# A change to a kernel

A Trainium2 kernel in Tile for eight cores. Each change is traced through the code before it is run; then its result is given, and at the end why.

## The inputs

From the reference program:

~~~python
D_MODEL = 1024
BATCH = 1
SEQ = 1024
DEPTH = 1
CHUNK = 64
HEAD_DIM = 64
RWKV_WIDTH = D_MODEL // 2
RWKV_HEADS = RWKV_WIDTH // HEAD_DIM
SC_WIDTH = D_MODEL // 4
SC_KERNEL = 3
CF_WIDTH = D_MODEL // 4
CF_KERNEL = 31
MIX_WIDTH = RWKV_WIDTH + SC_WIDTH + CF_WIDTH
IN_WIDTH = 3 * RWKV_WIDTH + 3 * SC_WIDTH + 2 * CF_WIDTH
DECAY_RANK = 64
ICLR_RANK = 64
GATE_RANK = 128
FFN_HIDDEN = ((8 * D_MODEL + 3 * 256 - 1) // (3 * 256)) * 256
NORM_EPS = 1e-6
LN_EPS = 1e-5
GN_EPS = 64e-5
kernel_name = "hymba_rwkv7_shortconv_conformer_trunk"
_drawn_inputs = setup_float32
def setup_float32(seed: int = 0) -> dict:
    key = jax.random.key(0)
    ks = iter(jax.random.split(key, 40))
    nrm = lambda shape, s: jax.random.normal(next(ks), shape, jnp.float32) * s
    unif = lambda shape: jax.random.uniform(next(ks), shape, jnp.float32)
    L = DEPTH
    return {
        "x": nrm((BATCH, SEQ, D_MODEL), 1.0),
        "w_in": nrm((L, D_MODEL, IN_WIDTH), D_MODEL ** -0.5),
        "mu_rkv": unif((L, 3 * RWKV_WIDTH)),
        "mu_wag": unif((L, 3, D_MODEL)),
        "w0": nrm((L, RWKV_WIDTH), 0.5),
        "w1": nrm((L, D_MODEL, DECAY_RANK), D_MODEL ** -0.5),
        "w2": nrm((L, DECAY_RANK, RWKV_WIDTH), 0.5 * DECAY_RANK ** -0.5),
        "a0": nrm((L, RWKV_WIDTH), 0.5),
        "a1": nrm((L, D_MODEL, ICLR_RANK), D_MODEL ** -0.5),
        "a2": nrm((L, ICLR_RANK, RWKV_WIDTH), 0.5 * ICLR_RANK ** -0.5),
        "g1": nrm((L, D_MODEL, GATE_RANK), D_MODEL ** -0.5),
        "g2": nrm((L, GATE_RANK, RWKV_WIDTH), GATE_RANK ** -0.5),
        "k_k": 0.85 + nrm((L, RWKV_WIDTH), 0.05),
        "k_a": 1.0 + nrm((L, RWKV_WIDTH), 0.05),
        "r_k": nrm((L, RWKV_HEADS, HEAD_DIM), 0.1),
        "lnx_g": 1.0 + nrm((L, RWKV_WIDTH), 0.05),
        "lnx_b": nrm((L, RWKV_WIDTH), 0.01),
        "sc_conv_w": nrm((L, SC_KERNEL, SC_WIDTH), SC_KERNEL ** -0.5),
        "cf_conv_w": nrm((L, CF_KERNEL, CF_WIDTH), CF_KERNEL ** -0.5),
        "cf_conv_b": nrm((L, CF_WIDTH), 0.01),
        "cf_ln_g": 1.0 + nrm((L, CF_WIDTH), 0.05),
        "cf_ln_b": nrm((L, CF_WIDTH), 0.01),
        "w_o": nrm((L, MIX_WIDTH, D_MODEL), MIX_WIDTH ** -0.5),
        "w_gate": nrm((L, D_MODEL, FFN_HIDDEN), D_MODEL ** -0.5),
        "w_up": nrm((L, D_MODEL, FFN_HIDDEN), D_MODEL ** -0.5),
        "w_down": nrm((L, FFN_HIDDEN, D_MODEL), FFN_HIDDEN ** -0.5),
        "pre_mix_g": 1.0 + nrm((L, D_MODEL), 0.05),
        "post_mix_g": 1.0 + nrm((L, D_MODEL), 0.05),
        "pre_ffn_g": 1.0 + nrm((L, D_MODEL), 0.05),
        "post_ffn_g": 1.0 + nrm((L, D_MODEL), 0.05),
    }
def setup_float32(seed=0):
    import zlib
    import numpy as np
    out = dict(_drawn_inputs(seed))
    spreads = {}
    factors = {'k_k': 64.0,
     'lnx_b': 21.553,
     'cf_conv_b': 7.924,
     'cf_ln_g': 2.705,
     'cf_ln_b': 22.234,
     'w1': 3.142,
     'w2': 3.128,
     'k_a': 3.255,
     'lnx_g': 4.107}
    for name, (base, spread) in spreads.items():
        noise = np.random.default_rng([zlib.crc32(name.encode()), seed]).standard_normal(out[name].shape)
        drawn = base * np.exp(spread * noise) if base else spread * noise
        out[name] = __import__('jax').numpy.asarray(drawn.astype(out[name].dtype))
    for name, factor in factors.items():
        out[name] = (out[name] * factor).astype(out[name].dtype)
    return out
def setup_inputs():
    return {k: jnp.asarray(v).astype(jnp.bfloat16) for k, v in setup_float32(0).items()}
~~~

## The kernel

This version passes the check below. Parts that the changes do not touch are left out, as marked.

~~~python
import numpy as np
import ml_dtypes
from concourse import mybir
from concourse.libnrt import PhysicalAddress, get_dma_mask_from_physical
from concourse.libnrt_rust import logical_to_physical_core_id
import concourse.bass as bass
AF = mybir.ActivationFunctionType
ALU = mybir.AluOpType
BF = mybir.dt.bfloat16
F32 = mybir.dt.float32
AX = mybir.AxisListType
G8 = [list(range(8))]
C8 = ("core_a", "core_b", "hbm")
def input_shard_spec():
    return {
        "w0": (None, C8),
        "a0": (None, C8),
        "k_k": (None, C8),
        "k_a": (None, C8),
        "lnx_g": (None, C8),
        "lnx_b": (None, C8),
        "r_k": (None, C8, None),
# ... lines 23 to 48 left out
    for bs in (16, 32, 64):
# ... lines 50 to 59 left out
def kernel(tc, ins, outs):
    nc = tc.nc
    V, S, PE, PL, SP = nc.vector, nc.scalar, nc.tensor, nc.gpsimd, nc.sync
# ... lines 63 to 69 left out
    pers = tc.alloc_tile_pool(name="pers", bufs=1)
    rw = tc.alloc_tile_pool(name="rw", bufs=1)
    early = tc.alloc_tile_pool(name="early", bufs=1, side="right")
    conv = tc.alloc_tile_pool(name="conv", bufs=1, side="right")
    ps = tc.alloc_tile_pool(name="ps", bufs=6, space=bass.MemoryType.PSUM)
    ps2 = tc.alloc_tile_pool(name="ps2", bufs=2, space=bass.MemoryType.PSUM)
    def T(pool, shape, dt, name, **k):
        return pool.tile(shape, dt, name=name, **k)
    def bank(name):
        return ps.tile([128, 512], F32, name=name, tag="b")
    def bank2(name):
        return ps2.tile([128, 512], F32, name=name, tag="cp")
    def bank2b(name):
        return ps2.tile([128, 1024], BF, name=name, tag="cp")
    def bankb(name):
        return ps.tile([128, 1024], BF, name=name, tag="b")
    ct = T(pers, [128, tab.shape[1]], BF, "ct")
    def cst(n):
        a, b = off[n]
        return ct[:, a:b]
# ... lines 90 to 114 left out
    w0z = T(pers, [128, 64], BF, "w0z")
    wg2 = T(pers, [128, 64], BF, "wg2")
    V.memset(wz2[:], 0.0)
    V.memset(wa2[:], 0.0)
    V.memset(w0z[:], 0.0)
    wrkv = T(early, [128, 8, 192], BF, "wrkv")
    for i in (1, 2, 0):
        SP.dma_start(out=wrkv[:, :, i * 64:(i + 1) * 64],
                     in_=w_in[:, bass.ds(pid * 64 + 512 * i, 64)].rearrange("(p a) n -> p a n", a=8))
    SP.dma_start(out=r2[0:3, 0:64], in_=ins["mu_rkv"][0].rearrange("(q c) -> q c", q=3)[:, bass.ds(pid * 64, 64)])
    SP.dma_start(out=wz2[0:64, :], in_=ins["w2"][0])
    SP.dma_start(out=wa2[64:128, :], in_=ins["a2"][0])
    SP.dma_start(out=w0z[0:1, :], in_=ins["w0"][0].unsqueeze(0))
# ... lines 128 to 132 left out
    def load_r1():
        return [
            PL.dma_start(out=r1[32:40, :], in_=ins["pre_ffn_g"][0].rearrange("(a p) -> a p", p=128)),
            PL.dma_start(out=r1[40:46, :], in_=ins["sc_conv_w"][0].rearrange("k (a p) -> (k a) p", p=128)),
            PL.dma_start(out=r1[46:108, :], in_=ins["cf_conv_w"][0].rearrange("k (a p) -> (k a) p", p=128)),
            PL.dma_start(out=r1[108:110, :], in_=ins["cf_conv_b"][0].rearrange("(a p) -> a p", p=128)),
            PL.dma_start(out=r1[110:112, :], in_=ins["cf_ln_g"][0].rearrange("(a p) -> a p", p=128)),
            PL.dma_start(out=r1[112:114, :], in_=ins["cf_ln_b"][0].rearrange("(a p) -> a p", p=128)),
        ]
# ... lines 142 to 145 left out
    def load_wo():
        l_ = [SP.dma_start(out=wo[:, b, :],
                           in_=ins["w_o"][0][0:512, :].rearrange("(R b p) n -> b R p n", b=4, p=16)[b]) for b in range(4)]
        l_ += [SP.dma_start(out=wo[:, 4 + 2 * b:6 + 2 * b, :],
                            in_=ins["w_o"][0][512 + 256 * b:768 + 256 * b, :].rearrange("(a p) n -> p a n", p=128))
               for b in range(2)]
        l_.append(SP.dma_start(out=gpo[:], in_=ins["post_mix_g"][0].partition_broadcast(128)))
        l_.append(SP.dma_start(out=gpf[:], in_=ins["post_ffn_g"][0].partition_broadcast(128)))
        return l_
    def load_wsc(i):
        return SP.dma_start(out=wsc[:, :, i * 256:(i + 1) * 256],
                            in_=w_in[:, 1536 + i * 256:1536 + (i + 1) * 256].rearrange("(p a) n -> p a n", a=8))
    OG = [(1, 2, 0, 512), (1, 2, 512, 1024), (4, 6, 0, 512), (2, 4, 0, 256), (6, 8, 0, 256), (4, 6, 512, 1024),
          (2, 4, 256, 640), (6, 8, 256, 640), (2, 4, 640, 1024), (6, 8, 640, 1024)]
    HB = [(i * 512, min(2816, (i + 1) * 512)) for i in range(6)]
    def const1(v, name):
        t_ = T(pers, [128, 1], F32, name)
        V.memset(t_[:], v)
        return t_[:]
# ... lines 165 to 170 left out
    def sigmoid(dst, src, shape, name, bias=0.0, pool=rw, scale=-1.0):
        e_ = T(pool, shape, F32, name + "_e")
        S.activation(out=e_[:], in_=src, func=AF.Exp, scale=scale, bias=bias)
        S.activation(out=e_[:], in_=e_[:], func=AF.Ln, bias=1.0)
        S.activation(out=dst, in_=e_[:], func=AF.Exp, scale=-1.0)
# ... lines 176 to 194 left out
    rkv = [T(rw, [128, 4, 128], BF, n) for n in ("r_eo", "k_eo", "v_eo")]
# ... lines 196 to 201 left out
    ET = mybir.EngineType
    def after(d_, name):
        tc.add_manual_dep(d_.ins, name, mybir.DependencyInfo(mybir.DependencyClass.Sync, mybir.DependencyReason.DATA))
# ... lines 205 to 214 left out
    def heat(n):
        for _ in range(n):
            PE.matmul(wb[:], lhsT=zt[:, 0:128], rhs=zt[:], start=True, stop=True)
    heat(10)
    S.activation(out=junk[:, 0:512], in_=xo[:, 0:512], func=AF.Square, accum_out=sso[:, 0:1])
    V.scalar_tensor_tensor(out=jv[:], in0=xo[:, 512:1024], scalar=1.0, in1=xo[:, 512:1024], op0=ALU.mult, op1=ALU.mult,
                           accum_out=ssd[:, 0:1])
    V.tensor_tensor(out=sso[:, 0:1], in0=sso[:, 0:1], in1=ssd[:, 0:1], op=ALU.add)
    V.tensor_copy(out=gf[:], in_=gT)
    V.tensor_copy(out=muf[:], in_=pTb[:, 0:24])
# ... lines 225 to 227 left out
    V.scalar_tensor_tensor(out=gl[:], in0=xl[:], scalar=1.0, in1=xl[:], op0=ALU.mult, op1=ALU.mult, accum_out=sl_[:])
    V.tensor_copy(out=sl2[:], in_=sl_[:])
# ... lines 230 to 234 left out
    V.tensor_scalar(out=dgo[:], in0=idn, scalar1=rso[:, 0:1], scalar2=None, op0=ALU.mult)
# ... lines 236 to 238 left out
    V.scalar_tensor_tensor(out=gl[:], in0=xl[:], scalar=flag[:], in1=gT, op0=ALU.mult, op1=ALU.mult)
    V.tensor_scalar(out=hs[:, :, 1:2], in0=gl[:].unsqueeze(2), scalar1=rl[:], scalar2=None, op0=ALU.mult)
    for n, (a0_, a1_) in enumerate(((0, 2), (4, 6), (6, 8))):
        V.tensor_tensor(out=hs[:, a0_:a1_, 2:130],
                        in0=hb[a0_ // 4][:, (a0_ % 4) * 128:(a0_ % 4 + 2) * 128].rearrange("p (a t) -> p a t", a=2),
                        in1=gT[:, a0_:a1_].unsqueeze(2).to_broadcast([128, 2, 128]), op=ALU.mult)
# ... lines 245 to 248 left out
    def send(c):
        inc = cc.remote_dma_broadcast_einops(hg[c][:].rearrange("p r a t -> p r (a t)"),
                                             hs[:, 2 * c:2 * c + 2, :].rearrange("p a t -> p (a t)"),
                                             remote_sem=cc.sems[c], repeat="R p c -> S p R c")
        cc.wait_inc(cc.sems[c], inc, acquire=[hg[c][:]])
# ... lines 254 to 256 left out
    for d_ in load_r1():
        tc.add_manual_dep(d_.ins, trig_h, mybir.DependencyInfo(mybir.DependencyClass.NoSync, mybir.DependencyReason.DATA))
    pjb = {}
    def proj_mm(q, h, c):
        if c == 0:
            pjb[q, h] = bank("pj%d%d" % (q, h))
        b_ = pjb[q, h]
        for a_ in range(2):
            a = 2 * c + a_
            for p in range(2):
                rhs = hg[c][:].rearrange("p (h i q) a t -> p h q i a t", h=2, q=2)[:, h, p, :, a_, 1:130]
                PE.matmul(b_[p * 64:(p + 1) * 64, 0:258].rearrange("p (c t) -> p c t", t=129),
                          lhsT=wrkv[:, a, q * 64:(q + 1) * 64], rhs=rhs, start=(a == 0), stop=(a == 7))
    def proj_ev(q, h):
        pm = rw.tile([128, 2, 129], BF, name="pm", tag="pm", bufs=2)
        src = pjb[q, h][:, 0:258].rearrange("p (c t) -> p c t", t=129)
        if q == 0:
            S.activation(out=pm[:], in_=src, func=AF.Copy, scale=mu_q[q])
        else:
            V.tensor_scalar(out=pm[:], in0=src, scalar1=mu_q[q], scalar2=None, op0=ALU.mult)
        V.scalar_tensor_tensor(out=rkv[q][:, 2 * h:2 * h + 2, :], in0=src[:, :, 1:129], scalar=omu[q],
                               in1=pm[:, :, 0:128], op0=ALU.mult, op1=ALU.add)
    r_, k_, v_ = [t_[:].rearrange("p i t -> p (i t)") for t_ in rkv]
    def EO(name, dt=BF):
        t_ = T(rw, [128, 512], dt, name)
        return t_
    def eo3(t_):
        return t_.rearrange("p (i t) -> p i t", i=4)
    def lora2(rhs_j, w_, name, mk):
        b2 = mk(name)
        for p in range(2):
            PE.matmul(b2[p * 64:(p + 1) * 64, :].rearrange("p (i t) -> p i t", i=4), lhsT=w_[:],
                      rhs=lall[:, :, rhs_j, :].rearrange("p (i q) t -> p q i t", q=2)[:, p], start=True, stop=True)
        return b2
    def to_tok(src3, name):
        b2 = bankb("tt" + name)
        for i in range(4):
            PE.transpose(b2[:, i * 128:(i + 1) * 128], src3[:, i, :], idn)
        return b2
    def diag(eng, j):
        return eng.tensor_scalar(out=dg[:, j, :], in0=idn, scalar1=pT[:, 40 + j:41 + j], scalar2=1.0, op0=ALU.mult, op1=ALU.mult)
# ... lines 298 to 303 left out
    cu = T(rw, [128, 2, 128], BF, "cu")
    xq = T(rw, [128, 2, 128], BF, "xq")
    rc = T(rw, [128, 128], F32, "rc")
    cst_ = {}
    def v3c(b2, n):
        return b2[:, 0:2 * n].rearrange("p (c t) -> p c t", c=2)
    def proj(i, cbs=(0, 1)):
        if 0 in cbs:
            cst_[i] = bank2("sc%d" % i)
        b2 = cst_[i]
        for cb_ in cbs:
            for a in range(8):
                PE.matmul(b2[:, cb_ * 160:(cb_ + 1) * 160], lhsT=wsc[:, a, i * 256 + cb_ * 128:i * 256 + cb_ * 128 + 128],
                          rhs=hTo[:, a, :], start=(a == 0), stop=(a == 7))
        return v3c(b2, 160)
    def conv_a():
        S.activation(out=sgc_e[:], in_=sgc_e[:], func=AF.Ln, bias=1.0)
        S.activation(out=sgc_e[:], in_=sgc_e[:], func=AF.Exp, scale=-1.0)
    def conv_b():
        V.tensor_tensor(out=uc[:], in0=v3c(cst_[3], 160), in1=sgc_e[:], op=ALU.mult)
    def conv_c():
        S.copy(out=us[:], in_=proj(2))
    def conv_e():
        V.tensor_tensor(out=us[:], in0=v3c(cst_[1], 160), in1=us[:], op=ALU.mult)
    def conv_g():
        S.copy(out=gbs[:], in_=v3c(cst_[0], 160)[:, :, 32:160])
    def conv_h():
        b2 = bank2("cvs")
        for cb_ in range(2):
            for k in range(3):
                PE.matmul(b2[:, cb_ * 128:(cb_ + 1) * 128], lhsT=dg[:, k * 2 + cb_, :], rhs=us[:, cb_, 30 + k:158 + k],
                          start=(k == 0), stop=(k == 2))
        V.tensor_tensor(out=scT[:], in0=v3c(b2, 128), in1=gbs[:], op=ALU.mult)
    cvl = [(cb_, k) for cb_ in range(2) for k in range(31)]
    def conv_i(n):
        if "cvc" not in cst_:
            cst_["cvc"] = bank2("cvc")
        for _ in range(n):
            if not cvl:
                return
            cb_, k = cvl.pop(0)
            PE.matmul(cst_["cvc"][:, cb_ * 128:(cb_ + 1) * 128], lhsT=dg[:, 6 + k * 2 + cb_, :], rhs=uc[:, cb_, 2 + k:130 + k],
                      start=(k == 0), stop=(k == 30))
    def conv_j():
        for cb_ in range(2):
            S.activation(out=cu[:, cb_, :], in_=cst_["cvc"][:, cb_ * 128:(cb_ + 1) * 128], func=AF.Identity,
                         bias=pT[:, 108 + cb_:109 + cb_])
    def conv_mean(src, name):
        b2 = bank(name)
        for cb_ in range(2):
            PE.matmul(b2[:, 0:128], lhsT=cst("mean"), rhs=src[:, cb_, :], start=(cb_ == 0), stop=(cb_ == 1))
        return b2
    def conv_k(b2):
        V.tensor_tensor(out=xc[:], in0=cu[:], in1=b2[:, 0:128].unsqueeze(1).to_broadcast([128, 2, 128]), op=ALU.subtract)
        S.activation(out=xq[:], in_=xc[:], func=AF.Square)
    def conv_l(b2):
        S.activation(out=rc[:], in_=b2[:, 0:128], func=AF.Ln, bias=eps_ln)
        S.activation(out=rc[:], in_=rc[:], func=AF.Exp, scale=-0.5)
    def conv_m():
        PL.tensor_tensor(out=xc[:], in0=xc[:], in1=rc[:].unsqueeze(1).to_broadcast([128, 2, 128]), op=ALU.mult)
    def conv_n1():
        for cb_ in range(2):
            S.activation(out=xc[:, cb_, :], in_=xc[:, cb_, :], func=AF.Identity, scale=pT[:, 110 + cb_:111 + cb_],
                         bias=pT[:, 112 + cb_:113 + cb_])
    def conv_n2():
        S.activation(out=sl_e[:], in_=xc[:], func=AF.Exp, scale=-1.0)
        S.activation(out=sl_e[:], in_=sl_e[:], func=AF.Ln, bias=1.0)
        S.activation(out=sl_e[:], in_=sl_e[:], func=AF.Exp, scale=-1.0)
    def conv_o():
        V.tensor_tensor(out=cfT[:], in0=xc[:], in1=sl_e[:], op=ALU.mult)
    kp = EO("kp")
    sq, tk, aE2, Bt, k2, Kt = EO("sq"), EO("tk"), EO("aE2"), EO("Bt"), EO("k2"), EO("Kt")
    E1, E2, E3, aa, gg = EO("E1"), EO("E2"), EO("E3"), EO("aa"), EO("gg")
    ri = EO("ri", F32)
    ze = T(rw, [128, 512], F32, "ze")
    ae = T(rw, [128, 512], F32, "ae")
# ... lines 380 to 383 left out
    AR = T(rw, [128, 4, 256], BF, "AR")
# ... lines 385 to 388 left out
    V.tensor_tensor(out=dhT[:], in0=hs[:, :, 1:129], in1=hs[:, :, 2:130], op=ALU.subtract)
    V.tensor_tensor(out=ww1[:], in0=ww[:], in1=pTb[:, 0:8].unsqueeze(2).to_broadcast([128, 8, 64]), op=ALU.mult)
    V.tensor_tensor(out=wa1[:], in0=wa[:], in1=pTb[:, 8:16].unsqueeze(2).to_broadcast([128, 8, 64]), op=ALU.mult)
    lh, lg_ps = bank2("lh"), bank("lg")
    for a in range(8):
        PE.matmul(lg_ps[:, 0:128], lhsT=wg1[:, a, :], rhs=hs[:, a, 2:130], start=(a == 0), stop=False)
# ... lines 395 to 402 left out
    V.tensor_copy(out=r2[:, 64:128], in_=r2[:, 0:64])
    PE.transpose(b1[:, 128:144], r2[:], idn[0:16, 0:16])
    V.tensor_copy(out=p2[:], in_=b1[:, 128:144])
    mu_q = [p2[:, i:i + 1] for i in range(3)]
    a0_, kk_, ka_, rk_, lg_, lb_ = [p2[:, i:i + 1] for i in (4, 5, 6, 7, 8, 9)]
    for i in range(3):
        V.tensor_scalar(out=p3[:, i:i + 1], in0=mu_q[i], scalar1=-1.0, scalar2=1.0, op0=ALU.mult, op1=ALU.add)
    V.tensor_scalar(out=p3[:, 3:4], in0=a0_, scalar1=-1.0, scalar2=None, op0=ALU.mult)
    V.tensor_scalar(out=p3[:, 4:5], in0=kk_, scalar1=-1.0, scalar2=None, op0=ALU.mult)
    V.tensor_scalar(out=p3[:, 5:6], in0=ka_, scalar1=-1.0, scalar2=1.0, op0=ALU.mult, op1=ALU.add)
    omu = [p3[:, i:i + 1] for i in range(3)]
    na0, nkk, omka = p3[:, 3:4], p3[:, 4:5], p3[:, 5:6]
    sigmoid(tw[:], lh[0:64, 0:128], [64, 128], "tw", pool=early, scale=-2.0)
    sigmoid(lsend[:, 1, :], lg_ps[:, 0:128], [128, 128], "tg", pool=early)
    V.tensor_copy(out=lsend[64:128, 0, :], in_=lh[64:128, 0:128])
    V.tensor_scalar(out=lsend[0:64, 0, :], in0=tw[:], scalar1=2.0, scalar2=-1.0, op0=ALU.mult, op1=ALU.add)
    inc = cc.remote_dma_broadcast_einops(lall[:].rearrange("p r j c -> p r (j c)"),
                                         lsend[:].rearrange("p j c -> p (j c)"),
# ... lines 421 to 428 left out
    after(SP.dma_start(out=ct[:, 642:], in_=tab_d[:, 642:]), trig_a)
# ... lines 430 to 434 left out
    for bs in (16, 32, 64):
        Zfs[bs] = T(rw, [128, 8, 128], BF, "Zf%d" % bs)
        tc.add_manual_dep(PL.memset(Zfs[bs][:], 0.0).ins, trig_l,
                          mybir.DependencyInfo(mybir.DependencyClass.NoSync, mybir.DependencyReason.DATA))
    S.copy(out=hTo[:, :, 32:160], in_=hs[:, :, 2:130])
    for c in range(3):
        if c == 2:
# ... lines 442 to 444 left out
            dgl = [j for j in range(68) if j % 2 == 0]
            for j in dgl[:4]:
                diag(V, j)
            dgl = dgl[4:]
            for j in range(1, 68, 2):
                tc.add_manual_dep(diag(PL, j).ins, trig_l, mybir.DependencyInfo(mybir.DependencyClass.NoSync, mybir.DependencyReason.DATA))
        for q in (1, 2, 0):
            for h in range(2):
                proj_mm(q, h, c)
    bh = bank2("trh")
    S.activation(out=junk[0:32, :], in_=xh[:], func=AF.Square, accum_out=sso[0:32, 1:2])
    S.activation(out=rso[0:32, 1:2], in_=sso[0:32, 1:2], func=AF.Ln, scale=1.0 / 1024, bias=eps_rms[0:32])
    S.activation(out=rso[0:32, 1:2], in_=rso[0:32, 1:2], func=AF.Exp, scale=-0.5)
    V.tensor_scalar(out=dgh[:], in0=idn[0:32, 0:32], scalar1=rso[0:32, 1:2], scalar2=flag[0:32], op0=ALU.mult, op1=ALU.mult)
# ... lines 459 to 462 left out
    for c8 in range(8):
        PE.matmul(zb[:, c8 * 64:(c8 + 1) * 64], lhsT=lall[:, c8, 0, :], rhs=wz2[:], start=True, stop=False)
        PE.matmul(zb[:, c8 * 64:(c8 + 1) * 64], lhsT=cst("one"), rhs=w0z[:], start=False, stop=True)
    for a in range(8):
        PE.matmul(bh[:, a * 32:(a + 1) * 32], lhsT=xh3[:, a, :], rhs=dgh[:], start=True, stop=True)
    V.tensor_tensor(out=hTo[:, :, 0:32], in0=bh[:, 0:256].rearrange("p (a t) -> p a t", a=8),
                    in1=gT.unsqueeze(2).to_broadcast([128, 8, 32]), op=ALU.mult)
    for q in (1, 2, 0):
        if q == 0:
            ab = lora2(0, wa2, "ab", bank2)
        for h in range(2):
            proj_mm(q, h, 3)
    S.activation(out=ze[:], in_=zb[:], func=AF.Exp, scale=-1.0)
    S.activation(out=ze[:], in_=ze[:], func=AF.Ln, bias=1.0)
    S.activation(out=sg[:].rearrange("p c j -> p (c j)"), in_=ze[:], func=AF.Exp, scale=-1.0, bias=mhalf)
    S.activation(out=ae[:], in_=ab[:], func=AF.Exp, scale=-1.0, bias=na0)
    for h in range(2):
        proj_ev(1, h)
    V.tensor_scalar(out=kp[:], in0=k_, scalar1=nkk, scalar2=None, op0=ALU.mult)
    cex = bank("cex")
    for c in range(8):
        p, i = c % 2, c // 2
        PE.matmul(cex[p * 64:(p + 1) * 64, i * 128:(i + 1) * 128], lhsT=sg[:, c, :], rhs=cst("tex"), start=True, stop=True)
    S.activation(out=sq[:], in_=k_, func=AF.Square, scale=nkk)
    S.activation(out=E3[:], in_=cex[:], func=AF.Exp)
    proj(4, (0,))
    ssk = bank("ssk")
    PE.matmul(ssk[:], lhsT=cst("blk"), rhs=sq[:], start=True, stop=True)
    S.activation(out=ri[:], in_=ssk[:], func=AF.Ln)
    S.activation(out=ri[:], in_=ri[:], func=AF.Exp, scale=-0.5)
    for h in range(2):
        proj_ev(2, h)
    cin = bank("cin")
    for c in range(8):
        p, i = c % 2, c // 2
        PE.matmul(cin[p * 64:(p + 1) * 64, i * 128:(i + 1) * 128], lhsT=sg[:, c, :], rhs=cst("tin"), start=True, stop=True)
    S.activation(out=ae[:], in_=ae[:], func=AF.Ln, bias=1.0)
    proj(4, (1,))
    b_ = to_tok(rkv[2][:], "v")
    b3 = b_[:, 0:512].rearrange("p (c j) -> p c j", j=64)
    V.scalar_tensor_tensor(out=tk[:], in0=ri[:], scalar=1e12, in1=kp[:], op0=ALU.min, op1=ALU.mult)
    V.tensor_tensor(out=AR[:, :, 0:128], in0=eo3(tk[:]), in1=eo3(E3[:]), op=ALU.mult)
    S.activation(out=aa[:], in_=ae[:], func=AF.Exp, scale=-1.0)
    for h in range(2):
        proj_ev(0, h)
    S.activation(out=E2[:], in_=cin[:], func=AF.Exp, scale=-1.0)
    S.activation(out=E1[:], in_=cin[:], func=AF.Exp)
    dnp = bank("dnp")
    hl = cst("hl")
    for c in range(8):
        p, i = c % 2, c // 2
        o_ = dnp[p * 64:(p + 1) * 64, i:i + 1]
        if c > 0:
            PE.matmul(o_, lhsT=sg[:, c - 1, :], rhs=hl[:, 0:1], start=True, stop=False)
        PE.matmul(o_, lhsT=sg[:, c, :], rhs=hl[:, 1:2], start=(c == 0), stop=True)
    gb = lora2(1, wg2, "gb", bank)
    proj(3)
    V.tensor_tensor(out=aE2[:], in0=aa[:], in1=E2[:], op=ALU.mult)
    V.scalar_tensor_tensor(out=Bt[:], in0=tk[:], scalar=-1.0, in1=aE2[:], op0=ALU.mult, op1=ALU.mult)
    V.tensor_tensor(out=AR[:, :, 128:256], in0=eo3(r_), in1=eo3(E1[:]), op=ALU.mult)
    S.activation(out=Dn[:], in_=dnp[:, 0:4], func=AF.Exp)
    S.activation(out=sgc_e[:], in_=v3c(cst_[4], 160), func=AF.Exp, scale=-1.0)
    S.copy(out=gg[:], in_=gb[:])
    Lm = T(rw, [128, 8, 128], BF, "Lm")
    D1 = T(rw, [128, 8, 128], BF, "D1")
    E1m = T(rw, [128, 8, 128], BF, "E1m")
    ArbT = T(rw, [128, 8, 128], BF, "ArbT")
    AKT = T(rw, [128, 8, 2, 128], BF, "AKT")
# ... lines 531 to 533 left out
    U = T(rw, [128, 8, 128], BF, "U")
# ... lines 535 to 539 left out
    W = T(rw, [128, 8, 128], BF, "W")
    MT = T(rw, [128, 4, 64], BF, "MT")
    ND = T(rw, [128, 4, 64], F32, "ND")
    RW = T(rw, [128, 4, 128], BF, "RW")
    rk2, BG, G2 = EO("rk2"), EO("BG"), EO("G2")
    q = T(rw, [128, 4, 64], BF, "q")
    mrecv = T(pers, [128, 4, 128], BF, "mrecv")
# ... lines 547 to 550 left out
    ym = T(rw, [128, 512], BF, "ym")
    s16 = cst("s16")
    b16 = cst("b16").rearrange("p (b j) -> p b j", j=16).unsqueeze(1)
    suiu = ct[:, off["su"][0]:off["iu"][1]]
    def par4(t_, p, i0=0, i1=4):
        return t_.rearrange("p (i q) t -> p q i t", q=2)[:, p, i0:i1]
    def cb(n, k):
        a = cst(n)
        return a.unsqueeze(1).to_broadcast([128, k, a.shape[1]])
    def level(dst, prods, nm):
        for h in range(2):
            b2 = bank(nm + str(h))
            for i in range(4):
                c = 4 * h + i
                PE.matmul(b2[:, i * 128:(i + 1) * 128], lhsT=prods[0][:, c, :], rhs=prods[1][:, c, :], start=True, stop=True)
            src = b2[:].rearrange("p (i t) -> p i t", i=4)
            V.tensor_copy(out=dst[:, 4 * h:4 * h + 2, :], in_=src[:, 0:2])
            S.copy(out=dst[:, 4 * h + 2:4 * h + 4, :], in_=src[:, 2:4])
    def clevel(dst, l_, src, nm, add):
        b2 = bank(nm)
        for c in range(8):
            o_ = b2[:, c * 16:(c + 1) * 16]
            PE.matmul(o_, lhsT=l_[:, c, :], rhs=s16 if src is None else src[:, c, :], start=True, stop=(add is None))
            if add is not None:
                PE.matmul(o_, lhsT=idn, rhs=s16 if add is True else add[:, c, :], start=False, stop=True)
        S.copy(out=dst[:], in_=b2[:, 0:128].rearrange("p (c j) -> p c j", j=16))
    def fill_g2(p, h):
        rows = slice(p * 64, (p + 1) * 64)
        b2 = bank("g2%d%d" % (p, h))
        for i in range(2):
            PE.matmul(b2[:, i * 256:(i + 1) * 256], lhsT=eo3(Kt[:])[rows, 2 * h + i, :], rhs=AR[rows, 2 * h + i, :], start=True, stop=True)
        o_ = par4(AKT[:].rearrange("p c k t -> p c (k t)"), p, 2 * h, 2 * h + 2)
        S.copy(out=o_, in_=b2[:].rearrange("p (i t) -> p i t", i=2))
        PL.tensor_tensor(out=o_, in0=o_, in1=suiu.unsqueeze(1).to_broadcast([128, 2, 256]), op=ALU.mult)
    def fill_tok(src, dst, name):
        b_ = to_tok(src, name)
        V.tensor_copy(out=dst, in_=b_[:, 0:512].rearrange("p (c j) -> p c j", j=64))
    def mix_part(j0, n, k=4):
        for j in range(j0, j0 + k):
            kb = (4, 5, 6, 7, 0, 1, 2, 3)[j]
            lhs = scT[:, kb - 4, :] if kb in (4, 5) else cfT[:, kb - 6, :] if kb in (6, 7) else mrecv[:, kb, :]
            PE.matmul(mixp[n][:], lhsT=lhs, rhs=wo[:, kb, n * 512:(n + 1) * 512], start=(j == 0), stop=(j == 7))
    def warm(n, name):
        wb = bank(name)
        for _ in range(n):
            PE.matmul(wb[:], lhsT=idn, rhs=ct[:, 0:512], start=True, stop=True)
    g3 = []
    for p in (0, 1):
        rows = slice(p * 64, (p + 1) * 64)
        b2 = bank("g3%d" % p)
        g3.append(b2[:].rearrange("p (i t) -> p i t", i=4))
        for i in range(4):
            PE.matmul(b2[:, i * 128:(i + 1) * 128], lhsT=AR[rows, i, 0:128], rhs=eo3(Bt[:])[rows, i, :], start=True, stop=True)
    S.copy(out=par4(Lm[:], 0), in_=g3[0])
    V.tensor_tensor(out=par4(D1[:], 1), in0=g3[1], in1=cb("d16", 4), op=ALU.mult)
    S.copy(out=par4(Lm[:], 1), in_=g3[1])
    V.tensor_tensor(out=par4(D1[:], 0), in0=par4(Lm[:], 0), in1=cb("d16", 4), op=ALU.mult)
    for p in range(2):
        rows = slice(p * 64, (p + 1) * 64)
        for h in range(2):
            b2 = bank("g1%d%d" % (p, h))
            for i in range(2):
                PE.matmul(b2[:, i * 256:(i + 1) * 256], lhsT=eo3(Bt[:])[rows, 2 * h + i, :], rhs=AR[rows, 2 * h + i, :], start=True, stop=True)
            b23 = b2[:].rearrange("p (i t) -> p i t", i=2)
            V.tensor_tensor(out=par4(E1m[:], p, 2 * h, 2 * h + 2), in0=b23[:, :, 0:128], in1=cb("e16", 2), op=ALU.mult)
            o_ = par4(ArbT[:], p, 2 * h, 2 * h + 2)
            S.copy(out=o_, in_=b23[:, :, 128:256])
            last_iu = PL.tensor_tensor(out=o_, in0=o_, in1=cb("iu", 2), op=ALU.mult).ins.name
    for j in dgl[6:]:
        tc.add_manual_dep(diag(PL, j).ins, last_iu, mybir.DependencyInfo(mybir.DependencyClass.NoSync, mybir.DependencyReason.DATA))
    conv_a()
    proj(2)
    level(D2, (E1m, D1), "d2")
    level(E2m, (D1, E1m), "e2")
    S.copy(out=us[:], in_=v3c(cst_[2], 160))
    clevel(Ucs[0], D1, None, "uc1", True)
    level(D4, (E2m, D2), "d4")
    conv_b()
    proj(1, (0,))
    clevel(Ucs[1], D2, Ucs[0], "uc2", Ucs[0])
    V.tensor_scalar(out=k2[:], in0=aa[:], scalar1=ka_, scalar2=omka, op0=ALU.mult, op1=ALU.add)
    V.tensor_tensor(out=k2[:], in0=k2[:], in1=k_, op=ALU.mult)
    V.tensor_tensor(out=Kt[:], in0=k2[:], in1=E2[:], op=ALU.mult)
    proj(1, (1,))
    conv_e()
    V.tensor_reduce(out=vsum[:], in_=b3, axis=AX.X, op=ALU.add)
    V.tensor_scalar(out=vsum[:], in0=vsum[:], scalar1=1.0 / 64, scalar2=None, op0=ALU.mult)
    V.tensor_tensor(out=vt[:], in0=b3, in1=vsum[:].unsqueeze(2).to_broadcast([128, 8, 64]), op=ALU.subtract)
    clevel(Ucs[2], D4, Ucs[1], "uc4", Ucs[1])
    proj(0, (0,))
# ... lines 641 to 644 left out
    fill_g2(0, 1)
    conv_g()
    for h in range(4):
        cs = slice(2 * h, 2 * h + 2)
        (PL if h == 3 else V).tensor_tensor(out=U[:, cs].rearrange("p c (b j) -> p c b j", j=16), in1=b16.to_broadcast([128, 2, 8, 16]),
                                            in0=Ucs[4][:, cs].unsqueeze(2).to_broadcast([128, 2, 8, 16]), op=ALU.mult)
    V.scalar_tensor_tensor(out=rk2[:], in0=r_, scalar=rk_, in1=k2[:], op0=ALU.mult, op1=ALU.mult)
    for bs in (16, 32, 64):
        nb = 64 // bs
        Zf = Zfs[bs]
        Zv = Zf[:].rearrange("p c (b q j) -> p c b q j", q=2, j=bs)[:, :, :, 1, :]
        Uo = U[:].rearrange("p c (b q j) -> p c b q j", q=2, j=bs)
        To = Tm[:].rearrange("p c (b q j) -> p c b q j", q=2, j=bs)
        mz = cst("mz%d" % bs).rearrange("p (b j) -> p b j", j=bs).unsqueeze(1).to_broadcast([128, 4, nb, bs])
        for h in range(2):
            cs = slice(4 * h, 4 * h + 4)
            b2 = bank("z%d%d" % (bs, h))
            for i in range(4):
                PE.matmul(b2[:, i * 64:(i + 1) * 64].rearrange("p (b j) -> p b j", j=bs), lhsT=Lm[:, 4 * h + i, :],
                          rhs=Uo[:, 4 * h + i, :, 1, :], start=True, stop=True)
            V.tensor_tensor(out=Zv[:, cs], in0=b2[:, 0:256].rearrange("p (c b j) -> p c b j", b=nb, j=bs), in1=mz, op=ALU.mult)
        if bs == 16:
            for j in dgl[:6]:
                diag(V, j)
            b8 = [bankb("t8%d" % h) for h in range(2)]
            for h in range(2):
                for i in range(4):
                    PE.transpose(b8[h][:, i * 128:(i + 1) * 128], U[:, 4 * h + i, :], idn)
                S.copy(out=Tm[:, 4 * h:4 * h + 4], in_=b8[h][:, 0:512].rearrange("p (c t) -> p c t", c=4))
            conv_h()
            bon = bank("bon")
            PE.matmul(bon[:], lhsT=cst("blk"), rhs=rk2[:], start=True, stop=True)
            V.tensor_tensor(out=BG[:], in0=bon[:], in1=v_, op=ALU.mult)
            V.scalar_tensor_tensor(out=BG[:], in0=BG[:], scalar=lb_, in1=gg[:], op0=ALU.add, op1=ALU.mult)
            V.tensor_scalar(out=G2[:], in0=gg[:], scalar1=lg_, scalar2=None, op0=ALU.mult)
        if bs == 32:
            conv_i(14)
        if bs == 64:
            conv_i(8)
        if bs == 32:
            fill_tok(AR[:, :, 0:128], Rt[:, :, 0:64], "a")
        if bs == 64:
            b_ = bank("akv")
            for c in range(8):
                PE.matmul(b_[:, c * 64:(c + 1) * 64], lhsT=AKT[:, c, 0, :], rhs=vt[:, c, :], start=True, stop=True)
            V.tensor_copy(out=Rt[:, :, 64:128], in_=b_[:].rearrange("p (c j) -> p c j", j=64))
        for h in range(2):
            cs = slice(4 * h, 4 * h + 4)
            b3 = bank("du%d%d" % (bs, h))
            for i in range(4):
                c = 4 * h + i
                o_ = b3[:, i * 64:(i + 1) * 64].rearrange("p (b j) -> p b j", j=bs)
                PE.matmul(o_, lhsT=Tm[:, c, :], rhs=Zv[:, c], start=True, stop=False)
                PE.matmul(o_, lhsT=idn, rhs=Uo[:, c, :, 1, :], start=False, stop=True)
            S.copy(out=Uo[:, cs, :, 1, :], in_=b3[:, 0:256].rearrange("p (c b j) -> p c b j", b=nb, j=bs))
        if bs < 64:
            for h in range(2):
                cs = slice(4 * h, 4 * h + 4)
                b4 = bank("dt%d%d" % (bs, h))
                for i in range(4):
                    c = 4 * h + i
                    o_ = b4[:, i * 64:(i + 1) * 64].rearrange("p (b j) -> p b j", j=bs)
                    PE.matmul(o_, lhsT=Zf[:, c, :], rhs=To[:, c, :, 0, :], start=True, stop=False)
                    PE.matmul(o_, lhsT=idn, rhs=To[:, c, :, 0, :], start=False, stop=True)
                fill_g2(1, h) if bs == 16 else conv_i(4)
                V.tensor_copy(out=To[:, cs, :, 0, :], in_=b4[:, 0:256].rearrange("p (c b j) -> p c b j", b=nb, j=bs))
    fill_tok(eo3(Bt[:]), Btok[:], "b")
    fill_tok(eo3(Kt[:]), Ktok[:], "k")
    level(W, (U, Rt), "w")
    conv_i(16)
    mtb, nbk, rwb = bank("mtb"), bank("nbk"), bank("rwb")
    for c in range(7):
        p, i = (c + 1) % 2, (c + 1) // 2
        o_ = nbk[p * 64:(p + 1) * 64, i * 64:(i + 1) * 64]
        PE.matmul(o_, lhsT=Btok[:, c, :], rhs=W[:, c, 64:128], start=True, stop=False)
        PE.matmul(o_, lhsT=Ktok[:, c, :], rhs=vt[:, c, :], start=False, stop=True)
# ... lines 721 to 723 left out
    for c in range(8):
        p, i = c % 2, c // 2
        PE.matmul(rwb[p * 64:(p + 1) * 64, i * 128:(i + 1) * 128], lhsT=W[:, c, 0:64], rhs=ArbT[:, c, :], start=True, stop=True)
    conv_i(len(cvl))
    conv_j()
    conv.release()
    early.release()
    gup = tc.alloc_tile_pool(name="gup", bufs=1, side="right", reuse_waits="tile")
    og = [T(gup, [128, r1_ - r0_, c1_ - c0_], BF, "og%d" % n) for n, (r0_, r1_, c0_, c1_) in enumerate(OG)]
    wgt, wup = [None] * 6, [None] * 6
    for i in range(5, -1, -1):
        for nm, lst in (("w_up", wup), ("w_gate", wgt)):
            lst[i] = gup.tile([128, 8, HB[i][1] - HB[i][0]], BF, name="%s%d" % (nm, i))
    def load_gu(i):
        a, b = HB[i]
        return [SP.dma_start(out=lst[i][:], in_=ins[nm][0][:, a:b].rearrange("(a p) n -> p a n", p=128))
                for nm, lst in (("w_gate", wgt), ("w_up", wup))]
# ... lines 741 to 743 left out
    V.tensor_tensor(out=ND[64:128], in0=nb3[64:128], in1=Dn[64:128].unsqueeze(2).to_broadcast([64, 4, 64]), op=ALU.mult)
    V.tensor_copy(out=q[64:128, 0, :], in_=ND[64:128, 0, :])
    V.tensor_tensor(out=MT[:], in0=mtb[:, 0:256].rearrange("p (i j) -> p i j", j=64), in1=cb("eye", 4), op=ALU.add)
    V.tensor_tensor(out=ND[0:64, 1:4], in0=nb3[0:64, 1:4], in1=Dn[0:64, 1:4].unsqueeze(2).to_broadcast([64, 3, 64]), op=ALU.mult)
    def step(c):
        p, i = c % 2, c // 2
        rows = slice(p * 64, (p + 1) * 64)
        cp = bank("cp")
        np_, ni = (c + 1) % 2, (c + 1) // 2
        nrows = slice(np_ * 64, (np_ + 1) * 64)
        PE.matmul(cp[nrows, 0:64], lhsT=MT[rows, i, :], rhs=q[rows, i, :], start=True, stop=True)
        V.scalar_tensor_tensor(out=q[nrows, ni, :], in0=cp[nrows, 0:64], scalar=Dn[nrows, ni:ni + 1],
                               in1=ND[nrows, ni, :], op0=ALU.mult, op1=ALU.add)
    def y_mm(c, ybs):
        p, i = c % 2, c // 2
        rows = slice(p * 64, (p + 1) * 64)
        o_ = ybs[p][:, (i % 2) * 64:(i % 2) * 64 + 64]
        PE.matmul(o_, lhsT=ArbT[:, c, :], rhs=W[:, c, 64:128], start=True, stop=False)
        PE.matmul(o_, lhsT=AKT[:, c, 1, :], rhs=vt[:, c, :], start=False, stop=(c == 0))
        if c > 0:
            PE.matmul(o_, lhsT=RW[rows, i, :], rhs=q[rows, i, :], start=False, stop=True)
    def half(t_, h, p):
        return t_[:, 256 * h:256 * h + 256].rearrange("p (i q j) -> p q i j", q=2, j=64)[:, p]
    def post1(h, ybs):
        for p in range(2):
            S.activation(out=half(ysq, h, p), in_=ybs[p][:, 0:128].rearrange("p (i j) -> p i j", j=64), func=AF.Square)
    def post2(h):
        ss4, rs4 = ssy[:, 4 * h:4 * h + 4], rsy[:, 4 * h:4 * h + 4]
        V.tensor_reduce(out=ss4, in_=ysq[:, 256 * h:256 * h + 256].rearrange("p (c j) -> p c j", j=64), axis=AX.X, op=ALU.add)
        S.activation(out=rs4, in_=ss4, func=AF.Ln, scale=1.0 / 64, bias=eps_gn)
        S.activation(out=rs4, in_=rs4, func=AF.Exp, scale=-0.5)
    def post3(h, ybs):
        rs4 = rsy[:, 4 * h:4 * h + 4]
        for p in range(2):
            V.tensor_tensor(out=half(yn, h, p), in0=ybs[p][:, 0:128].rearrange("p (i j) -> p i j", j=64),
                            in1=rs4.rearrange("p (i q) -> p q i", q=2)[:, p].unsqueeze(2).to_broadcast([128, 2, 64]), op=ALU.mult)
        b2 = bankb("yT%d" % h)
        for i in range(2):
            PE.transpose(b2[:, i * 128:(i + 1) * 128], yn[:, 256 * h + i * 128:256 * h + (i + 1) * 128], idn)
        return b2
    def post4(h, b2):
        hs = slice(256 * h, 256 * h + 256)
        V.tensor_tensor(out=ym[:, hs], in0=b2[:, 0:256], in1=G2[:, hs], op=ALU.mult)
        for p in range(2):
            rows = slice(p * 64, (p + 1) * 64)
            o_ = msend[:].rearrange("p (i q) t -> p q i t", q=2)[:, p, 2 * h:2 * h + 2, :]
            V.tensor_tensor(out=o_, in0=eo3(ym[:])[rows, 2 * h:2 * h + 2, :], in1=eo3(BG[:])[rows, 2 * h:2 * h + 2, :], op=ALU.add)
    yb0 = [bank("yb0%d" % p) for p in range(2)]
    def rw_out(h):
        V.tensor_tensor(out=RW[:, 2 * h:2 * h + 2], in0=rwb[:].rearrange("p (i t) -> p i t", i=4)[:, 2 * h:2 * h + 2],
                        in1=AR[:, 2 * h:2 * h + 2, 128:256], op=ALU.add)
    step(1)
    rw_out(0)
    y_mm(0, yb0)
    step(2)
    rw_out(1)
    y_mm(1, yb0)
    step(3)
    cm = conv_mean(cu, "cmean")
    y_mm(2, yb0)
    step(4)
    conv_k(cm)
    y_mm(3, yb0)
    post1(0, yb0)
    step(5)
    yb1 = [bank("yb1%d" % p) for p in range(2)]
    y_mm(4, yb1)
    step(6)
    y_mm(5, yb1)
    cv = conv_mean(xq, "cvar")
    post2(0)
    y_mm(6, yb1)
    y_mm(7, yb1)
    post1(1, yb1)
    conv_l(cv)
    mixp = [bank2("mix0"), bank2("mix1")]
    mix_part(0, 0, 1)
    mix_part(0, 1, 1)
    t0 = post3(0, yb0)
    post2(1)
    post4(0, t0)
    mix_part(1, 0, 1)
    mix_part(1, 1, 1)
    warm(2, "wm2")
    t1 = post3(1, yb1)
    conv_m()
    conv_n1()
    conv_n2()
    post4(1, t1)
    conv_o()
    warm(3, "wm0")
    mix_part(2, 0, 2)
# ... lines 836 to 849 left out
    late = tc.alloc_tile_pool(name="late", bufs=1, reuse_waits="tile")
    wdn = []
    for i, (a, b) in enumerate(HB):
        nb = (b - a) // 128
        t_ = late.tile([128, nb, 1024], BF, name="wdn%d" % i)
# ... lines 855 to 857 left out
    def rms_tail(banks, nm, also=None):
        ss = T(late, [128, 2], F32, nm + "ss")
        jk = late.tile([128, 2, 512], BF, name=nm + "jk", tag="jk")
        rs = T(late, [128, 1], F32, nm + "rs")
        bs_ = T(late, [128, 1], F32, nm + "bs")
        for n in range(2):
            S.activation(out=jk[:, n, :], in_=banks[n], func=AF.Square, accum_out=ss[:, n:n + 1])
            if n == 1:
                V.tensor_scalar(out=bs_[:], in0=ss[:, 0:1], scalar1=1.0 / 1024, scalar2=1e-6, op0=ALU.mult, op1=ALU.add)
            if also is not None:
                also(n)
# ... lines 869 to 878 left out
        V.scalar_tensor_tensor(out=x1b[:, n, :], in0=x1[:, n, :], scalar=rsm[:, 0:1], in1=xo[:, n * 512:(n + 1) * 512],
                               op0=ALU.mult, op1=ALU.add)
    for n in range(len(OG)):
        d_ = PL.memset(og[n][:], 0.0)
        tc.add_manual_dep(d_.ins, trig, mybir.DependencyInfo(mybir.DependencyClass.NoSync, mybir.DependencyReason.DATA))
# ... lines 884 to 886 left out
        b_ = bankb("trh2%d" % n)
# ... lines 888 to 890 left out
        V.tensor_tensor(out=h2T[:, 4 * n:4 * n + k_n, :], in0=b_[:, 0:k_n * 128].rearrange("p (a t) -> p a t", a=k_n),
                        in1=gpre2[:, 4 * n:4 * n + k_n].unsqueeze(2).to_broadcast([128, k_n, 128]), op=ALU.mult)
# ... lines 893 to 896 left out
    V.tensor_scalar(out=dgr[:], in0=idn, scalar1=rs[:, 0:1], scalar2=None, op0=ALU.mult)
    rsB = T(late, [128, 128], F32, "rsB")
    for n in range(2):
        V.scalar_tensor_tensor(out=x1[:, n, :], in0=x1[:, n, :], scalar=rsm[:, 0:1], in1=xo[:, n * 512:(n + 1) * 512],
                               op0=ALU.mult, op1=ALU.add)
    V.tensor_scalar(out=gpf[:], in0=gpf[:], scalar1=32.0, scalar2=None, op0=ALU.mult)
    man.__exit__(None, None, None)
    fT = T(late, [128, 22, 128], BF, "fT")
    fo = [ps2.tile([128, 512], F32, name="fo%d" % n, tag="cp") for n in range(2)]
    for i, (a, b) in enumerate(HB):
# ... lines 907 to 913 left out
        sf = late.tile([128, 512], F32, name="sf", tag="sf", bufs=2)
# ... lines 915 to 918 left out
        sg_ = late.tile([128, 512], F32, name="sgp", tag="sgp", bufs=1)
        rb3 = rsB[:].unsqueeze(1).to_broadcast([128, nb, 128])
        sf3, sg3 = [t_[:, 0:nb * 128].rearrange("p (m t) -> p m t", t=128) for t_ in (sf, sg_)]
        V.tensor_tensor(out=sg3, in0=gbk[:, 0:nb * 128].rearrange("p (m t) -> p m t", t=128), in1=rb3, op=ALU.mult)
        S.activation(out=sf[:, 0:nb * 128], in_=sg_[:, 0:nb * 128], func=AF.Silu)
        V.tensor_tensor(out=sf3, in0=sf3, in1=rb3, op=ALU.mult)
        V.tensor_tensor(out=fT[:, 4 * i:4 * i + nb, :], in0=ubk[:, 0:nb * 128].rearrange("p (m t) -> p m t", t=128),
                        in1=sf[:, 0:nb * 128].rearrange("p (m t) -> p m t", t=128), op=ALU.mult)
# ... lines 927 to 941 left out
        V.tensor_tensor(out=tmf[:, n, :], in0=fo[n][:], in1=gpf[:, n * 512:(n + 1) * 512], op=ALU.mult)
    NP = 4
# ... lines 944 to 946 left out
        V.scalar_tensor_tensor(out=ob2[:, n, :], in0=tmf2[:, n, :], scalar=frs[:, 0:1], in1=x12[:, n, :], op0=ALU.mult, op1=ALU.add)
# ... lines 948 to 966 left out
    def put(n):
        r0_, r1_, c0_, c1_ = OG[n]
        SP.dma_start(out=out[r0_ * 128:r1_ * 128, c0_:c1_].rearrange("(r p) c -> p r c", p=128), in_=og[n][:])
# ... lines 970 to 978 left out
~~~

## The check

Each version is built for the chip and then run in the instruction-level simulator with its race detector on. The run must end, and the outputs must be finite and agree with the reference within bounds. A version can fail by a data race, a semaphore race, a deadlock, NaN or inf, wrong values, a read of memory that it has not written, or a refusal by the build. The simulator fills memory that was never written with NaN and refuses most reads of bytes that still belong to an earlier tile. Tile gives a tile its slot at its first write; tiles of one tag take their slots in the order in which the code first writes them, while other ready work may be reordered; a deadlock over slots is found when the kernel is built.

## Change 1, to the kernel above

~~~diff
--- before.py
+++ after.py
@@ -118,7 +118,7 @@
     V.memset(wa2[:], 0.0)
     V.memset(w0z[:], 0.0)
     wrkv = T(early, [128, 8, 192], BF, "wrkv")
-    for i in (1, 2, 0):
+    for i in (1, 0, 2):
         SP.dma_start(out=wrkv[:, :, i * 64:(i + 1) * 64],
                      in_=w_in[:, bass.ds(pid * 64 + 512 * i, 64)].rearrange("(p a) n -> p a n", a=8))
     SP.dma_start(out=r2[0:3, 0:64], in_=ins["mu_rkv"][0].rearrange("(q c) -> q c", q=3)[:, bass.ds(pid * 64, 64)])
@@ -270,7 +270,7 @@
     def proj_ev(q, h):
         pm = rw.tile([128, 2, 129], BF, name="pm", tag="pm", bufs=2)
         src = pjb[q, h][:, 0:258].rearrange("p (c t) -> p c t", t=129)
-        if q == 0:
+        if (q, h) == (2, 1):
             S.activation(out=pm[:], in_=src, func=AF.Copy, scale=mu_q[q])
         else:
             V.tensor_scalar(out=pm[:], in0=src, scalar1=mu_q[q], scalar2=None, op0=ALU.mult)
@@ -353,8 +353,9 @@
         for cb_ in range(2):
             PE.matmul(b2[:, 0:128], lhsT=cst("mean"), rhs=src[:, cb_, :], start=(cb_ == 0), stop=(cb_ == 1))
         return b2
-    def conv_k(b2):
+    def conv_k1(b2):
         V.tensor_tensor(out=xc[:], in0=cu[:], in1=b2[:, 0:128].unsqueeze(1).to_broadcast([128, 2, 128]), op=ALU.subtract)
+    def conv_k2():
         S.activation(out=xq[:], in_=xc[:], func=AF.Square)
     def conv_l(b2):
         S.activation(out=rc[:], in_=b2[:, 0:128], func=AF.Ln, bias=eps_ln)
@@ -448,7 +449,7 @@
             dgl = dgl[4:]
             for j in range(1, 68, 2):
                 tc.add_manual_dep(diag(PL, j).ins, trig_l, mybir.DependencyInfo(mybir.DependencyClass.NoSync, mybir.DependencyReason.DATA))
-        for q in (1, 2, 0):
+        for q in (1, 0, 2):
             for h in range(2):
                 proj_mm(q, h, c)
     bh = bank2("trh")
@@ -467,8 +468,8 @@
         PE.matmul(bh[:, a * 32:(a + 1) * 32], lhsT=xh3[:, a, :], rhs=dgh[:], start=True, stop=True)
     V.tensor_tensor(out=hTo[:, :, 0:32], in0=bh[:, 0:256].rearrange("p (a t) -> p a t", a=8),
                     in1=gT.unsqueeze(2).to_broadcast([128, 8, 32]), op=ALU.mult)
-    for q in (1, 2, 0):
-        if q == 0:
+    for q in (1, 0, 2):
+        if q == 2:
             ab = lora2(0, wa2, "ab", bank2)
         for h in range(2):
             proj_mm(q, h, 3)
@@ -491,23 +492,18 @@
     S.activation(out=ri[:], in_=ssk[:], func=AF.Ln)
     S.activation(out=ri[:], in_=ri[:], func=AF.Exp, scale=-0.5)
     for h in range(2):
-        proj_ev(2, h)
+        proj_ev(0, h)
     cin = bank("cin")
     for c in range(8):
         p, i = c % 2, c // 2
         PE.matmul(cin[p * 64:(p + 1) * 64, i * 128:(i + 1) * 128], lhsT=sg[:, c, :], rhs=cst("tin"), start=True, stop=True)
     S.activation(out=ae[:], in_=ae[:], func=AF.Ln, bias=1.0)
     proj(4, (1,))
-    b_ = to_tok(rkv[2][:], "v")
-    b3 = b_[:, 0:512].rearrange("p (c j) -> p c j", j=64)
-    V.scalar_tensor_tensor(out=tk[:], in0=ri[:], scalar=1e12, in1=kp[:], op0=ALU.min, op1=ALU.mult)
-    V.tensor_tensor(out=AR[:, :, 0:128], in0=eo3(tk[:]), in1=eo3(E3[:]), op=ALU.mult)
     S.activation(out=aa[:], in_=ae[:], func=AF.Exp, scale=-1.0)
-    for h in range(2):
-        proj_ev(0, h)
     S.activation(out=E2[:], in_=cin[:], func=AF.Exp, scale=-1.0)
     S.activation(out=E1[:], in_=cin[:], func=AF.Exp)
-    dnp = bank("dnp")
+    proj_ev(2, 0)
+    dnp = ssk
     hl = cst("hl")
     for c in range(8):
         p, i = c % 2, c // 2
@@ -520,6 +516,7 @@
     V.tensor_tensor(out=aE2[:], in0=aa[:], in1=E2[:], op=ALU.mult)
     V.scalar_tensor_tensor(out=Bt[:], in0=tk[:], scalar=-1.0, in1=aE2[:], op0=ALU.mult, op1=ALU.mult)
     V.tensor_tensor(out=AR[:, :, 128:256], in0=eo3(r_), in1=eo3(E1[:]), op=ALU.mult)
+    proj_ev(2, 1)
     S.activation(out=Dn[:], in_=dnp[:, 0:4], func=AF.Exp)
     S.activation(out=sgc_e[:], in_=v3c(cst_[4], 160), func=AF.Exp, scale=-1.0)
     S.copy(out=gg[:], in_=gb[:])
@@ -620,6 +617,10 @@
         tc.add_manual_dep(diag(PL, j).ins, last_iu, mybir.DependencyInfo(mybir.DependencyClass.NoSync, mybir.DependencyReason.DATA))
     conv_a()
     proj(2)
+    b_ = to_tok(rkv[2][:], "v")
+    b3 = b_[:, 0:512].rearrange("p (c j) -> p c j", j=64)
+    V.scalar_tensor_tensor(out=tk[:], in0=ri[:], scalar=1e12, in1=kp[:], op0=ALU.min, op1=ALU.mult)
+    V.tensor_tensor(out=AR[:, :, 0:128], in0=eo3(tk[:]), in1=eo3(E3[:]), op=ALU.mult)
     level(D2, (E1m, D1), "d2")
     level(E2m, (D1, E1m), "e2")
     S.copy(out=us[:], in_=v3c(cst_[2], 160))
@@ -648,7 +649,6 @@
         cs = slice(2 * h, 2 * h + 2)
         (PL if h == 3 else V).tensor_tensor(out=U[:, cs].rearrange("p c (b j) -> p c b j", j=16), in1=b16.to_broadcast([128, 2, 8, 16]),
                                             in0=Ucs[4][:, cs].unsqueeze(2).to_broadcast([128, 2, 8, 16]), op=ALU.mult)
-    V.scalar_tensor_tensor(out=rk2[:], in0=r_, scalar=rk_, in1=k2[:], op0=ALU.mult, op1=ALU.mult)
     for bs in (16, 32, 64):
         nb = 64 // bs
         Zf = Zfs[bs]
@@ -671,14 +671,10 @@
                 for i in range(4):
                     PE.transpose(b8[h][:, i * 128:(i + 1) * 128], U[:, 4 * h + i, :], idn)
                 S.copy(out=Tm[:, 4 * h:4 * h + 4], in_=b8[h][:, 0:512].rearrange("p (c t) -> p c t", c=4))
+        if bs == 32:
+            V.scalar_tensor_tensor(out=rk2[:], in0=r_, scalar=rk_, in1=k2[:], op0=ALU.mult, op1=ALU.mult)
             conv_h()
-            bon = bank("bon")
-            PE.matmul(bon[:], lhsT=cst("blk"), rhs=rk2[:], start=True, stop=True)
-            V.tensor_tensor(out=BG[:], in0=bon[:], in1=v_, op=ALU.mult)
-            V.scalar_tensor_tensor(out=BG[:], in0=BG[:], scalar=lb_, in1=gg[:], op0=ALU.add, op1=ALU.mult)
-            V.tensor_scalar(out=G2[:], in0=gg[:], scalar1=lg_, scalar2=None, op0=ALU.mult)
-        if bs == 32:
-            conv_i(14)
+            conv_i(8)
         if bs == 64:
             conv_i(8)
         if bs == 32:
@@ -711,6 +707,10 @@
     fill_tok(eo3(Bt[:]), Btok[:], "b")
     fill_tok(eo3(Kt[:]), Ktok[:], "k")
     level(W, (U, Rt), "w")
+    bon = bank("bon")
+    PE.matmul(bon[:], lhsT=cst("blk"), rhs=rk2[:], start=True, stop=True)
+    V.tensor_scalar(out=G2[:], in0=gg[:], scalar1=lg_, scalar2=None, op0=ALU.mult)
+    V.tensor_tensor(out=BG[:], in0=bon[:], in1=v_, op=ALU.mult)
     conv_i(16)
     mtb, nbk, rwb = bank("mtb"), bank("nbk"), bank("rwb")
     for c in range(7):
@@ -802,31 +802,34 @@
     cm = conv_mean(cu, "cmean")
     y_mm(2, yb0)
     step(4)
-    conv_k(cm)
+    conv_k1(cm)
     y_mm(3, yb0)
     post1(0, yb0)
     step(5)
+    V.scalar_tensor_tensor(out=BG[:, 0:256], in0=BG[:, 0:256], scalar=lb_, in1=gg[:, 0:256], op0=ALU.add, op1=ALU.mult)
+    conv_k2()
     yb1 = [bank("yb1%d" % p) for p in range(2)]
     y_mm(4, yb1)
+    post2(0)
     step(6)
+    cv = conv_mean(xq, "cvar")
     y_mm(5, yb1)
-    cv = conv_mean(xq, "cvar")
-    post2(0)
     y_mm(6, yb1)
     y_mm(7, yb1)
+    t0 = post3(0, yb0)
+    conv_l(cv)
     post1(1, yb1)
-    conv_l(cv)
     mixp = [bank2("mix0"), bank2("mix1")]
     mix_part(0, 0, 1)
     mix_part(0, 1, 1)
-    t0 = post3(0, yb0)
     post2(1)
+    conv_m()
     post4(0, t0)
+    V.scalar_tensor_tensor(out=BG[:, 256:512], in0=BG[:, 256:512], scalar=lb_, in1=gg[:, 256:512], op0=ALU.add, op1=ALU.mult)
     mix_part(1, 0, 1)
     mix_part(1, 1, 1)
     warm(2, "wm2")
     t1 = post3(1, yb1)
-    conv_m()
     conv_n1()
     conv_n2()
     post4(1, t1)
~~~

### Trace

1. Hunks in diff order.
 - `wrkv` load order and the `proj_mm` orders become (1, 0, 2); `ab` is built at q == 2.
 - `proj_ev` uses ScalarE only for (2, 1).
 - `conv_k` splits into `conv_k1` (xc) and `conv_k2` (xq).
 - `proj_ev(0, h)` takes the place of `proj_ev(2, h)`; the `ttv` transpose, the write of `tk` and the write of `AR[:, :, 0:128]` leave this place; `proj_ev(2, 0)` enters; `dnp = ssk`.
 - `proj_ev(2, 1)` goes after the r half of `AR`.
 - After `conv_a()` and `proj(2)`: `ttv`, `tk` and `AR[:, :, 0:128]` appear.
 - `rk2` and `conv_h` move to bs == 32; `conv_i(14)` becomes `conv_i(8)`; `bon`, `G2` and `BG` move after `level(W, ...)`.
 - The tail reorders `conv_k2`, `post2(0)`, `post3(0)`, `conv_l`, `conv_m`, and finishes `BG` in two halves.

2. Projection order. Each `pjb[q, h]` gets its bank at c == 0, in the order (1,0), (1,1), (0,0), (0,1), (2,0), (2,1): six tiles of tag `b` against `bufs=6`. `proj_ev(1, 0)` and `proj_ev(1, 1)` end two of them, which serves `cex` and `ssk`. `proj_ev(0, h)` ends two more, which serves `cin` and leaves one for `gb`; `cex` also ends at the `E3` activation. Tag `b` supply is enough here. `ab` uses tag `cp`, which this does not touch.

3. `mu_q` and `omu` are written from `p2` and `p3` before any `proj_ev`, so the choice of engine in `proj_ev` changes nothing about who writes the scalars. ScalarE reading PSUM with a per-partition scale is the form that q == 0 used. `pm` has two buffers and its readers follow each write. Closed.

4. `dnp = ssk`. The last reader of `ssk` is `S.activation(out=ri[:], in_=ssk[:], func=AF.Ln)`, written before the `dnp` matmuls. Same tile, so Tile orders PE's later write after that read. Accumulation: c = 0 writes column 0 of partitions 0-63 with start and stop; c = 1 opens its own group on partitions 64-127, column 0, with `start=True` on `sg[:, 0, :]` and closes with `sg[:, 1, :]`; c = 7 does the same at column 3. PE runs matmuls in program order, and the Trainium skill (PSUM page) says a `first_mm` clears only bits, not data, so finished columns survive. `Dn` reads columns 0:4, all written. That closes.

5. Now `tk`. It is made by `sq, tk, aE2, Bt, k2, Kt = EO(...)`, and `EO` only calls `T(rw, [128, 512], ...)`; no write. Before the change the write was `V.scalar_tensor_tensor(out=tk[:], in0=ri[:], ..., in1=kp[:], ...)`, ahead of the `aa` activation. The question is who reads `tk` before the new place of that write.
 - `V.scalar_tensor_tensor(out=Bt[:], in0=tk[:], scalar=-1.0, in1=aE2[:], ...)` stands right after the `aE2` product, in the block that follows `proj(3)`.
 - The new write of `tk` stands after `conv_a()` and `proj(2)`, which come after the whole `g3` and `g1` blocks.
 So in traced order the read of all 512 columns comes first. Tile derives dependencies from the access order as written: this pair becomes write-after-read, which holds the write of `tk` behind the read. Scheduling freedom cannot put the write first.

6. Is there an earlier write under that name? The printed uses of `tk` are this read, the moved write, and the `AR` product. Unprinted lines 380-388 could in principle touch it, but `kp` and `ri`, its sources, are made later, so no useful value could exist there; lines 531-550 come after the `Bt` read. Nothing printed fills it.

7. The same hunk moves `V.tensor_tensor(out=AR[:, :, 0:128], ...)`. Its readers before the new place: `PE.matmul(b2[:, i * 128:(i + 1) * 128], lhsT=AR[rows, i, 0:128], rhs=eo3(Bt[:])[rows, i, :], ...)` for p = 0, i = 0 up to p = 1, i = 3, and the `g1` matmuls with `rhs=AR[rows, 2 * h + i, :]`, 256 columns wide, whose first 128 are this half. Only columns 128:256 are written by then. A second set of unwritten reads, feeding `Lm`, `D1`, `E1m`, and it comes after the `Bt` read in the data chain, since `g3` needs `Bt` too.

8. `ttv` later: `b3` is first read by the `vsum` reduce and `vt` subtraction, both after the new transpose; `rkv[2]` is complete after `proj_ev(2, 1)`. The inner `b3 = bank("du...")` rebinding comes later than `vt`. Harmless.

9. The depthwise count: `cvl` has 62 entries; bs 32 takes 8, then `conv_i(4)` twice, bs 64 takes 8, then 16, and `conv_i(len(cvl))` drains the rest before `conv_j`. In tag `cp`, `cvs` is read by `scT` and `cvc` follows. At bs == 32 the first `diag` columns 0-5 exist: evens 0, 2, 4 from VectorE in `dgl[:4]`, odds on GpSimd.

10. `BG`: first product after `bon`; half 0 is finished after `step(5)`, ahead of `post4(0, t0)`, and half 1 ahead of `post4(1, t1)`. `post4(h)` reads columns 256h to 256h+256 of `BG` only. The orders match.

11. Tail banks: at `post3(0, yb0)` the live tag `b` tiles are two `yb0`, two `yb1`, `cv` and `yT0`, six in all; `cp` tiles of `step` have ended. `conv_k2` follows `conv_k1` and precedes `cvar`. `conv_m` follows `conv_l`. Nothing found here.

12. Weighing. One fault is certain on every schedule: `Bt` consumes `tk` before anything writes it, with the unwritten `AR` half behind it. NaN would spread from there, and a build objection to a tile read with no slot is conceivable, but the thing met first is the read of never-written memory. Forecast: the version fails at the `Bt` instruction's read of `tk`.

Verdict before the run: it reads memory that it has not written, or goes out of bounds (chance of passing: 2 in 100).

### Result

The version read memory that it had not written, or went out of bounds.

~~~text
concourse.bass_interp.WorkerFailure: Worker process crashed during simulation: 1 (exit code 1), 2 (exit code 1), 4 (exit code 1), 5 (exit code 1), 6 (exit code 1), 7 (exit code 1), 8 (exit code 1)
Worker 1 raised RuntimeError: Attempt to read data for sbuf tensor AR_299 (id: 91) accessed memory that's uninitialized
(The other workers' errors are in this exception's `raised`, and on stderr.)
~~~

## Trying a fix

Step 7 found it: worker 1's AR_299 is `AR`, whose columns 0:128 the `g3` and `g1` matmuls read too early. Step 5's `tk` slip is unnamed but must be cured too. Both writes must precede `Bt`; ahead of `aa` their sources are ready, and `ttv` may stay late.

~~~diff
--- before.py
+++ after.py
@@ -500,4 +500,6 @@
     S.activation(out=ae[:], in_=ae[:], func=AF.Ln, bias=1.0)
     proj(4, (1,))
+    V.scalar_tensor_tensor(out=tk[:], in0=ri[:], scalar=1e12, in1=kp[:], op0=ALU.min, op1=ALU.mult)
+    V.tensor_tensor(out=AR[:, :, 0:128], in0=eo3(tk[:]), in1=eo3(E3[:]), op=ALU.mult)
     S.activation(out=aa[:], in_=ae[:], func=AF.Exp, scale=-1.0)
     S.activation(out=E2[:], in_=cin[:], func=AF.Exp, scale=-1.0)
@@ -620,6 +622,4 @@
     b_ = to_tok(rkv[2][:], "v")
     b3 = b_[:, 0:512].rearrange("p (c j) -> p c j", j=64)
-    V.scalar_tensor_tensor(out=tk[:], in0=ri[:], scalar=1e12, in1=kp[:], op0=ALU.min, op1=ALU.mult)
-    V.tensor_tensor(out=AR[:, :, 0:128], in0=eo3(tk[:]), in1=eo3(E3[:]), op=ALU.mult)
     level(D2, (E1m, D1), "d2")
     level(E2m, (D1, E1m), "e2")
~~~

`tk` and the first half of `AR` are now written before `Bt`, `g3` and `g1`, from `ri`, `kp` and `E3`, all made earlier. No tile or bank is added: `ttv` holds one of six tag `b` banks until `vt`, and the levels between free theirs. The tail peaks at six with `yT0`. The remaining risk is a second fault that the first hid in the reordered tail or in a left-out line; the count found none. Chance of passing: 88 in 100.

The patched version passed the check.

The pass confirms that the two early writes suffice; neither edit was run alone, nor the patched version on a chip. It cures the fault and gives up only the late place of `tk` and half of `AR`. "Both writes must precede `Bt`" is false: only `tk` must, while `AR[:, :, 0:128]` needs to precede `g3`. Directly before `aE2` would also serve both.

## Why change 1 failed

The deciding rule is that a read whose value is used needs an earlier write in the code: Tile takes dependencies in written order, so it holds a write placed below its reader behind that reader. The first half comes from the check and the message. Before the change, both writes stood ahead of `aa`, and so above every reader.

The message names a tensor, not an instruction. The `g3` stationary load is the likely reader. The Trainium skill's TensorE page makes LDWEIGHTS a separate instruction, and the data of that load do not come from `Bt`, so it may run before `Bt`'s read of `tk`.

The read of `tk` follows the same rule. A chip (not run) would be harmed too: `Bt` and `g3` would compute from leftover bytes, as the code's order shows.

The trace in hindsight. The forecast of the kind of failure was right. Steps 5 and 7 decided it: both moved writes stand below their readers, and step 7 covers the tensor that the message names.

Step 7's "it comes after the `Bt` read in the data chain, since `g3` needs `Bt` too" holds for `rhs` alone: `lhsT` is `AR`, which needs no `Bt`. Step 12's "the version fails at the `Bt` instruction's read of `tk`" is not borne out: the printed error is about `AR`.

Step 6 and the claim "Only columns 128:256 are written by then" leaned on left-out lines; the message settles that for `AR` alone. The patched version mends `tk` together with `AR`, so its pass does not show what the `tk` slip alone would have done.

To carry over. When a change moves a producer down past other blocks, list every reader of each buffer it writes, column ranges included, and check that none that needs the moved value stands above the new place. For a matmul, check the stationary and moving operands separately when asking which unwritten read comes first.
